# A change to a kernel

A Trainium2 kernel in Tile. Each change is traced through the code before it is run; then its result is given, and at the end why.

## The inputs

From the reference program:

~~~python
D_MODEL = 1024
BATCH = 1
SEQ = 512
DEPTH = 2
HEAD_DIM = 64
A_Q_HEADS = 8
A_KV_HEADS = 2
A_GROUP = A_Q_HEADS // A_KV_HEADS
WINDOW = 128
BLOCK = 128
B_HEADS = 8
A_WIDTH = A_Q_HEADS * HEAD_DIM
A_KV_WIDTH = A_KV_HEADS * HEAD_DIM
B_WIDTH = B_HEADS * HEAD_DIM
ATTN_WIDTH = A_WIDTH + B_WIDTH
ATTN_SPLITS = (A_WIDTH, A_KV_WIDTH, A_KV_WIDTH, B_WIDTH, B_WIDTH, B_WIDTH, B_HEADS, ATTN_WIDTH)
ATTN_IN = sum(ATTN_SPLITS)
REL_BUCKETS = 32
REL_MAX_EXACT = 16
REL_MAX_DIST = 128
LRU_WIDTH = D_MODEL
LRU_BLOCKS = 8
LRU_BLOCK_W = LRU_WIDTH // LRU_BLOCKS
CONV_WIDTH = 4
LRU_C = 8.0
N_ATTN_LAYERS = (DEPTH + 1) // 2
N_LRU_LAYERS = DEPTH // 2
EPS = 1e-6
NSA_HEADS = 8
NSA_GROUPS = 2
NSA_HPG = NSA_HEADS // NSA_GROUPS
CMP_LEN = 32
CMP_STRIDE = 16
CMP_HIDDEN = 256
SEL_BLK = 64
N_SEL = 16
WINDOW_2 = 512
DSA_HEADS = 8
DSA_KV_RANK = 128
IDX_HEADS = 8
IDX_DIM = 64
DSA_TOPK = 256
DIFF_HEADS = 8
DIFF_DIM = 64
D_FF = 4 * D_MODEL
NUM_BUCKETS = 32
MAX_DISTANCE = 128
def setup_inputs(seed=0):
    out = dict(first_inputs(seed))
    for name, value in second_inputs(seed + 1).items():
        if name != "x":
            out[name + "_2"] = value
    return out
def setup_inputs(seed=0):
    import zlib
    import numpy as np
    out = dict(_drawn_inputs(seed))
    spreads = {}
    factors = {'rel_bias': 8.0,
     'norm_g': 6.516,
     'ada_b': 2.855,
     'attn_sinks': 8.0,
     'attn_b_f': 3.394,
     'lru_conv_b': 4.838,
     'lru_b_a': 8.0,
     'lru_b_x': 8.0,
     'ada_b_2': 3.618,
     'nsa_pe_k_2': 8.0,
     'nsa_w1_k_2': 3.467,
     'nsa_w2_k_2': 3.543,
     'dsa_kv_norm_2': 8.0,
     'diff_subln_2': 8.0}
    for name, (base, spread) in spreads.items():
        noise = np.random.default_rng([zlib.crc32(name.encode()), seed]).standard_normal(out[name].shape)
        drawn = base * np.exp(spread * noise) if base else spread * noise
        out[name] = __import__('jax').numpy.asarray(drawn.astype(out[name].dtype))
    for name, factor in factors.items():
        out[name] = (out[name] * factor).astype(out[name].dtype)
    return out
~~~

## The kernel

This version passes the check below. Parts that the changes do not touch are left out, as marked.

~~~python
import math
from contextlib import ExitStack
import numpy as np
import concourse.bass as bass
import concourse.tile as tile
from concourse import mybir
from concourse._compat import with_exitstack
F32 = mybir.dt.float32
F32R = mybir.dt.float32r
AF = mybir.ActivationFunctionType
OP = mybir.AluOpType
AX = mybir.AxisListType
PSUM = bass.MemoryType.PSUM
DRAM = bass.MemoryType.DRAM
D = 1024
S = 512
KC = D // 128
NB = S // 128
# ... lines 19 to 28 left out
    return ((a, a + n),)
def _pair(base, j):
    return _t(base + j * 64, 64) + _t(base + (j + 4) * 64, 64)
def _weave(w, a):
    out, used = [], 0
    for i, x in enumerate(w):
        out.append(x)
        want = -(-(i + 1) * len(a) // len(w))
# ... lines 37 to 42 stand in the diff
    src, b = _ada_src(s)
    return [("c", src, _t(b + j * 128) + _t(b + D + j * 128), (s, j, k)) for j in range(KC) for k in range(2)]
def _ada_row(s):
    src, b = _ada_src(s)
    return [("r", src, _t(b + 2 * D + q * 256, 256), (s, q, k)) for q in range(4) for k in range(2)]
def _w(src, *tiles):
    return [("w", src, t, None) for t in tiles]
def _cols(src, start, n):
    return _w(src, *[_t(start + 128 * i) for i in range(n)])
def _tm(src, *groups):
    return [("t", src, g, k) for g in groups for k in range(2)]
def _out(src, k0, c, scale=None):
    return [("o", src, (k0 + g, half), scale) for half in range(2) for g in range(0, c, 2)]
def _mlp(l, s):
    items, k = [], 0
    for n, c in enumerate(MLP_CHUNKS):
        last = n == len(MLP_CHUNKS) - 1
        items += _cols(f"mlp_w1_2/{l}", 128 * k, c) + _out(f"mlp_w2_2/{l}", k, c, s if last else None)
        k += c
    return items
def _items():
    w = "attn_w_in/0"
    first = sum((_pair(0, j) for j in range(4)), ()) + _t(512, 256)
    c = _ada_cols(0)
    it = []
    for j in range(KC):
        it += c[2 * j:2 * j + 2] + [("k", w, first, j)]
    w0 = _tm(w, _t(2304, 8) + _t(1792, 252), _t(2044, 260)) + _cols(w, 1280, 4) + _cols(w, 768, 4)
# ... lines 71 to 77 stand in the diff
    w2 += _cols(w, 512, 2) + _cols(w, 768, 1) + _cols(w, 1024, 1)
    w2 += [("n", f"nsa_w1_{n}_2/0", (k, 4), 256) for n in "kv" for k in range(0, 16, 4)]
# ... lines 80 to 96 stand in the diff
    if kind == "o":
        return 2 * 512
    if kind == "n":
        return p[1] * extra
    return {"w": KC, "k": 1}.get(kind, KC // 2) * sum(b - a for a, b in p)
ITEMS = _items()
VECS = [("c", 8), ("c2", 8), ("ng", 16), ("adab", 6 * 16), ("cw", 32), ("cb", 8), ("ba", 8), ("bx", 8), ("lam", 8),
        ("fg", 8), ("lng", 32), ("lnb", 32), ("sub", 1), ("pek", 16), ("pev", 16), ("w2k", 128), ("w2v", 128)]
ROWS = [("fg", 1024), ("lng", 4096), ("lnb", 4096), ("gate", 6144), ("sink", 8), ("bf", 8), ("kvn", 128), ("lam", 256)]
# ... lines 106 to 112 left out
VOFF, NV = _offsets(VECS)
# ... lines 114 to 139 left out
def _arrays(i):
    def mat(src):
        name, l = src.split("/")
# ... lines 143 to 145 left out
    for kind, src, p, extra in ITEMS:
        if src == "uk_uv":
            a = np.concatenate([i["dsa_w_uk_2"][0].reshape(128, 512), i["dsa_w_uv_2"][0].reshape(128, 512)], axis=1)
        elif kind == "o":
            m = mat(src)
            if src.startswith(("attn", "ev")):
                m = m[swap]
            k, half = p
            a = m[k * 128:k * 128 + 256, half * 512:half * 512 + 512].reshape(2, 128, 512).transpose(1, 0, 2)
        elif kind == "n":
            a = mat(src)[p[0] * 128:(p[0] + p[1]) * 128].reshape(p[1], 128, extra).transpose(1, 0, 2)
        else:
            m = np.concatenate([mat(src)[:, a:b] for a, b in p], axis=1)
            a = m.reshape(KC, 128, m.shape[1]).transpose(1, 0, 2)
            if kind == "k":
# ... lines 161 to 196 left out
def tile_two_blocks(ctx: ExitStack, tc: tile.TileContext, A: dict, out: bass.AP, dbg=None):
    nc = tc.nc
    V, ACT, G, PE = nc.vector, nc.scalar, nc.gpsimd, nc.tensor
# ... lines 200 to 204 left out
    def tl(shape, tag, bufs=1, dt=F32):
        count[0] += 1
        return sb.tile(shape, dt, tag=tag, bufs=bufs, name=f"{tag}_{count[0]}")
    NPS = {"A": 4, "B": 2, "C": 2}
    def pt_(tag):
        count[0] += 1
        return pp.tile([128, 512], F32, tag=tag, bufs=NPS[tag], name=f"ps{tag}_{count[0]}")
    def buf(k, dt=F32):
        return tl([128, KC, S], f"P{k}", 1, dt)
    def new_h(k):
        return buf(k, F32R), buf(k + 1, F32R)
    def show(name, ap):
        if dbg is not None and name in dbg:
# ... lines 218 to 226 left out
    def vc(name, a=0, n=None):
        o, w = VOFF[name]
        return vec[:, o + a:o + (w if n is None else a + n)]
# ... lines 230 to 243 left out
    def small(n, tag="sm", bufs=8):
        return tl([128, n], f"{tag}{n}", bufs)
    def rsqrt(o, v):
        n = v.shape[-1]
        G.tensor_tensor(o, v, half_neg.to_broadcast([128, n]) if n > 1 else half_neg, OP.pow)
# ... lines 249 to 255 left out
    for it in ITEMS:
# ... lines 257 to 262 left out
    st = {"loaded": 0, "proc": 0, "acc": None, "go": False}
    raw, hl = {}, {}
    ready, released, done = [], set(), [False] * len(ITEMS)
# ... lines 266 to 280 left out
    def split(i):
        w = _width(ITEMS[i])
        kind, src, p, s = ITEMS[i]
# ... lines 284 to 292 left out
    def flush():
        while pend:
            pend.pop(0)()
    def ada(i):
        kind, src, p, (s, j, kh) = ITEMS[i]
# ... lines 298 to 314 left out
        if kind == "c":
            if j == 0:
                ada_col[s] = tl([128, 2, 8], "adac", 4)
            def fin():
                ps = pt_("C")
                for q in range(2):
                    PE.matmul(ps[:, q:q + 1], acc[:, q * 128:q * 128 + 128], ones[:, 0:1], start=True, stop=True)
                V.tensor_copy(ada_col[s][:, :, j], ps[:, 0:2])
        else:
# ... lines 324 to 326 left out
            def fin():
                ps = pt_("C")
                PE.matmul(ps[:, :256], ones, acc, start=True, stop=True)
                g = grow[s][:, j * 256:j * 256 + 256]
                V.scalar_tensor_tensor(g, ps[:, :256], 0.0 if s < 2 else 1.0, g, OP.add, OP.add)
        pend.append(fin)
    def first_ada(accs):
# ... lines 334 to 344 left out
        st["proc"] = i + 2
        load()
    class Weight:
        def __init__(self, i):
            self.i = i
            w = _width(ITEMS[i])
            if is_w[i]:
                k = {"w": KC, "t": 4, "o": 2, "k": 6}[ITEMS[i][0]]
# ... lines 353 to 357 left out
    def process():
        i = st["proc"]
        load()
        assert st["loaded"] > i and can(i), (i, ITEMS[i])
        if ITEMS[i][0] in "cr":
            ada(i)
            done[i] = True
        else:
            if is_w[i]:
                split(i)
                done[i] = True
            ready.append(i)
        st["proc"] = i + 1
        load()
    def ahead():
        while st["go"] and st["proc"] < len(ITEMS) and len(ready) < LOOK and st["loaded"] > st["proc"] and can(st["proc"]):
            process()
    def get():
        while not ready:
            process()
        w = Weight(ready.pop(0))
        ahead()
        return w
    def rel(w):
        if is_w[w.i]:
            released.add(word[w.i])
        else:
            done[w.i] = True
            load()
        ahead()
    def mm3(ps, lh, ll, rh, rl, start, stop):
        PE.matmul(ps, lh, rh, start=start, stop=False)
        PE.matmul(ps, lh, rl, start=False, stop=False)
        PE.matmul(ps, ll, rh, start=False, stop=stop)
    def fm_k(ps, w, h, k, t0=0, n=S):
        mm3(ps[:, t0:t0 + n], w.h[:, k, :], w.l[:, k, :], h[0][:, k, t0:t0 + n], h[1][:, k, t0:t0 + n], k == 0, k == KC - 1)
    def tm_half(ps, w, n, h, tb, kh):
        t = slice(tb * 128, tb * 128 + 128)
        for k in range(4):
            mm3(ps[:, :n], h[0][:, 4 * kh + k, t], h[1][:, 4 * kh + k, t], w.h[:, k, :n], w.l[:, k, :n],
                k + kh == 0, k + kh == 4)
    late, defer = [], []
    def run_late():
        while late:
            late.pop(0)()
    def run_deferred(n=None):
        for _ in range(len(defer) if n is None else n):
            defer.pop(0)()
    def fm_steps(h, ev):
        box = {}
        def a():
            n = len(defer)
# ... lines 410 to 416 stand in the diff
            rel(box["w"])
            late.append(lambda: ev(box["ps"]))
        return [a, b]
    def tm_steps(h, n, ev):
        box = {}
        def step(tb):
            def f():
                nd = len(defer)
                if tb == 0:
                    box["w"] = [get(), get()]
                ps = pt_("A")
                for kh in range(2):
                    tm_half(ps, box["w"][kh], n, h, tb, kh)
                    if tb == NB - 1:
                        rel(box["w"][kh])
                run_deferred(nd)
                late.append(lambda: ev(tb, ps))
# ... lines 434 to 442 left out
    def copy_to(dst, scale=None):
        def ev(ps):
            if scale is None:
                ACT.copy(dst, ps)
            else:
                ACT.mul(dst, ps, scale)
        return ev
    def rms(src, dst, eps):
        ss, v, rs = small(1), small(1), small(1)
        ACT.activation(dst, src, AF.Square, accum_out=ss)
# ... lines 453 to 468 stand in the diff
                    PE.transpose(ps[:, q * 256 + t * 128:q * 256 + t * 128 + 128],
                                 n[:, 2 * half + t, (2 * b + q) * 128:(2 * b + q) * 128 + 128], ident)
            for q in range(2):
                c = 2 * b + q
                f = tl([128, 512], "h32", 3)
                t = slice(half * 256, half * 256 + 256)
                ACT.activation(f[:, :256], ps[:, q * 256:q * 256 + 256], AF.Identity, bias=bc[:, c:c + 1], scale=sc[:, c:c + 1])
                if q == 0:
                    V.tensor_copy(h[0][:, c, t], f[:, :256])
                else:
                    ACT.copy(h[0][:, c, t], f[:, :256])
                V.tensor_tensor(h[1][:, c, t], f[:, :256], h[0].bitcast(F32)[:, c, t], OP.subtract)
# ... lines 481 to 483 left out
    def mod_cols(s, g, b=None):
        o, _ = VOFF["adab"]
        ab = vec[:, o + 16 * s:o + 16 * s + 16].rearrange("p (a b) -> p a b", a=2)
        t = tl([128, 2, 8], "adat", 2)
        V.tensor_tensor(t, ada_col[s], ab, OP.add)
        sc = tl([128, 2, 8], "modc", 2)
        V.tensor_scalar(sc[:, 1, :], t[:, 1, :], 1.0, None, OP.add)
        if b is None:
            V.tensor_copy(sc[:, 0, :], t[:, 0, :])
        else:
            u = small(8)
            V.tensor_tensor(u, sc[:, 1, :], b, OP.mult)
# ... lines 496 to 540 stand in the diff
        V.tensor_tensor(t, ps, grow[s][:, f], OP.mult)
        if alpha is None:
            V.tensor_tensor(x[:, tb, f], x[:, tb, f], t, OP.add)
        else:
            V.scalar_tensor_tensor(x[:, tb, f], x[:, tb, f], alpha, t, OP.mult, OP.add)
    def out_steps(s, y, k0, alpha):
        box = {}
        def step(half, tb):
            f, t = slice(half * 512, half * 512 + 512), slice(tb * 128, tb * 128 + 128)
            def go():
                if tb == 0:
                    box[half] = [get(), get()]
                ps = pt_("A")
                for k in range(4):
                    w = box[half][k // 2]
                    mm3(ps, y[0][:, k0 + k, t], y[1][:, k0 + k, t], w.h[:, k % 2, :], w.l[:, k % 2, :], k == 0, k == 3)
                    if tb == NB - 1 and k % 2:
                        rel(w)
                late.append(lambda: accumulate(s, tb, f, ps, alpha))
            return go
        return [step(half, tb) for half in range(2) for tb in range(NB)]
    def out_chunk(s, y, c, alpha):
        for half in range(2):
            pss = [pt_("A") for _ in range(NB)]
            for g in range(0, c, 2):
                w = get()
                for tb in range(NB):
                    t = slice(tb * 128, tb * 128 + 128)
                    for k in range(2):
                        mm3(pss[tb], y[0][:, g + k, t], y[1][:, g + k, t], w.h[:, k, :], w.l[:, k, :], g + k == 0, g + k == c - 1)
# ... lines 571 to 593 stand in the diff
        G.dma_start(t, row_ap(name, k * D, D))
        return t
    def affine(g, b):
        for tb in range(NB):
            G.tensor_tensor(x[:, tb, :], x[:, tb, :], g, OP.mult)
            if b is not None:
                G.tensor_tensor(x[:, tb, :], x[:, tb, :], b, OP.add)
    brow = [dr.tile([8, BAND], F32, name="brow0"), dr.tile([16, BL], F32, name="brow1")]
    brep = [dr.tile([8, 128, BAND], F32, name="brep0"), dr.tile([16, 128, BL], F32, name="brep1")]
    def bias_rows():
        oh, bsb = erow[0:33, 0:BAND + BL], erow[0:16, BAND + BL:2 * (BAND + BL)]
        parts = []
        for c0, n, o, w in ((0, 8, 0, BAND), (8, 16, BAND, 512), (8, 16, BAND + 512, BL - 512)):
            ps = pt_("A")
            PE.matmul(ps[:n, :w], tab[:, c0:c0 + n], oh[:, o:o + w], start=True, stop=True)
            parts.append((bsb[:n, o:o + w], ps[:n, :w]))
        def rest():
            for d, ps in parts:
                ACT.copy(d, ps)
            G.dma_start(brow[0], bsb[:8, :BAND])
            G.dma_start(brow[1], bsb[:16, BAND:])
        return rest
    def replicate(k):
        r0, w = brow[k][0:1, :], (BAND, BL)[k]
        G.dma_start(brep[k], bass.AP(tensor=r0.tensor, offset=r0.offset, ap=[[w, 8 + 8 * k], [0, 128], [1, w]]))
    def bias_pair(ha, hb, n=512):
        t = tl([128, 2, 512], "bias", 2)
        for k, h in enumerate((ha, hb)):
            b, w = (brep[0][h], BAND) if h < 8 else (brep[1][h - 8], BL)
            G.dma_start(t[:, k, :n], bass.AP(tensor=b.tensor, offset=b.offset + 127, ap=[[w - 1, 128], [1, n]]))
        return t
    def pipeline(units, fill=(), need=None):
        fill, n = list(fill), len(units)
        total, taken = len(fill), 0
        def pop(upto):
            nonlocal taken
            while taken < min(upto, total):
# ... lines 631 to 651 left out
        while taken < total:
# ... lines 653 to 655 left out
        PE.matmul(ps, q, k, start=True, stop=True)
    def softmax_front(segs, z, ps, m, l):
        for i, g in enumerate(segs):
# ... lines 659 to 665 left out
        ps = pt_("B")
# ... lines 667 to 669 left out
    def unit(segs, pv_blocks, coef=None, before=None, sums=None, finish=None):
# ... lines 671 to 684 left out
        def n_():
# ... lines 686 to 707 left out
    def dense_unit(qbs, q, k, v, before, pvo, coef=None, first=True, last=True, finish=None):
# ... lines 709 to 741 left out
        ps = pt_("B")
# ... lines 743 to 745 left out
        V.scalar_tensor_tensor(col0[:, 1, j:j + 1], ps[:, 1:2], one_b[:, j:j + 1], vc("ng", j, 1), OP.add, OP.mult)
# ... lines 747 to 796 left out
        ps = pt_("B")
        for tb in range(NB):
# ... lines 799 to 802 left out
    def ev_f(tb, ps):
        V.tensor_tensor(ftok[:, tb, :], ps[:, 0:8], bfrow, OP.add)
        ACT.copy(bv[:, tb, 0:252], ps[:, 8:260])
# ... lines 806 to 823 left out
    def forget_sums():
        softplus_neg(nlogf.rearrange("p a b -> p (a b)"), ftok.rearrange("p a b -> p (a b)"), 32)
        def sums():
# ... lines 827 to 846 left out
    def stage(j):
        def fin():
            ACT.copy(fa[:, j, :], pvs[j])
        return fin
    units = []
    for j in range(4):
        bt = {}
        def before(z, segs, j=j, bt=bt):
# ... lines 855 to 859 left out
        def sums(segs, m, l, j=j):
# ... lines 861 to 864 left out
        for u2 in range(2):
# ... lines 866 to 879 left out
            units.append(unit(segs, blocks, None, before, sums, stage(j) if u2 else None))
    fill = tm_steps(h, 260, ev_f)
    fill += tm_steps(h, 260, lambda tb, ps: ACT.copy(bv[:, tb, 252:512], ps[:, :260]))
    fill.append(forget_sums)
# ... lines 884 to 890 left out
    for j in range(4):
        fbt = {}
        def before(z, segs, j=j, fbt=fbt):
            if not fbt:
                t = tl([128, 2, 512], "bias", 2)
                G.dma_start(t, bass.AP(tensor=frow[0:1, :].tensor, offset=frow[0:1, :].offset + 2 * j * S,
                                       ap=[[0, 128], [S, 2], [1, S]]))
                fbt[0] = t
            for g in segs:
                b, o, n, qb = g["b"], g["o"], g["n"], g["qb"]
                G.tensor_scalar(z[:, b, o:o + n], fbt[0][:, b, :n], 1.0, nftot[:, qb, 2 * j + b:2 * j + b + 1], OP.mult, OP.add)
                G.tensor_tensor(z[:, b, o + n - 128:o + n], z[:, b, o + n - 128:o + n], cm, OP.add)
                g["bias"] = z[:, b, o:o + n]
        for qbs in QGROUPS:
            units.append(dense_unit(qbs, bq[:, j, :], bk[:, j, :], lambda b, kb, j=j: bv[:, kb, 128 * j + 64 * b:128 * j + 64 * b + 64],
# ... lines 906 to 908 left out
    def gated(c):
        def f():
            if not y:
                y.extend(new_h(0))
            t = tl([128, 512], "h32", 3)
# ... lines 914 to 917 left out
    for c in range(KC):
# ... lines 919 to 926 left out
    n1 = tl([128, NB, D], "acc")
    h = new_h(2)
    wax = [tl([128, 8, 128], "pt", 2) for _ in range(2)]
    for k in range(2):
        G.dma_start(wax[k].rearrange("p a b -> p (a b)"), A["lruw"][:, k * 1024:k * 1024 + 1024])
    sp4 = tl([128, 8], "sp4")
    softplus_neg(sp4, vc("lam"), 8)
    V.tensor_scalar(sp4, sp4, -4.0, None, OP.mult)
    hb = tl([128, 16], "hb")
    V.tensor_scalar(hb, vc("ba", 0, 16), 0.5, None, OP.mult)
    L = {}
    def lru_front(c):
        def ev(ps):
            if not L:
                L["hs"], t = buf(0), buf(1)
                L["a"], L["w"] = t[:, 0:4, :], t[:, 4:8, :]
                a = tl([128, NB, D], "acc")
                L["gx"] = a[:, 0:2, :].rearrange("p a b -> p (a b)").rearrange("p (t c) -> p t c", t=4)
# ... lines 945 to 951 stand in the diff
            def rest():
                pr, pi = pt_("B"), pt_("B")
                PE.matmul(pr, wax[0][:, c, :], xc, start=True, stop=True)
                PE.matmul(pi, wax[1][:, c, :], xc, start=True, stop=True)
                rt, t = xp[:, 512:1024], xp[:, 0:512]
                a, w, gx = (L[n][:, c % 4, :] for n in ("a", "w", "gx"))
                ACT.activation(rt, pr, AF.Tanh, bias=hb[:, c:c + 1], scale=0.5)
                it = tl([128, 512], "h32", 3)
                ACT.activation(it, pi, AF.Tanh, bias=hb[:, 8 + c:9 + c], scale=0.5)
                ACT.activation(t, rt, AF.Tanh, bias=sp4[:, c:c + 1], scale=sp4[:, c:c + 1])
                ACT.activation(a, rt, AF.Exp, bias=sp4[:, c:c + 1], scale=sp4[:, c:c + 1])
                V.scalar_tensor_tensor(gx, it, 1.0, xc, OP.add, OP.mult)
                ACT.activation(it, a, AF.Square)
                V.scalar_tensor_tensor(w, it, 1.0, t, OP.add, OP.mult)
            defer.append(rest)
        return ev
    def lru_scan(c4):
        def f():
            for c in range(c4, c4 + 4):
                ACT.activation(L["w"][:, c % 4, :], L["w"][:, c % 4, :], AF.Sqrt, scale=-0.25)
            for c in range(c4, c4 + 4):
# ... lines 973 to 985 stand in the diff
            lru_scan(0)()
        b()
        run_late()
    def lru_gate(c):
        def ev(ps):
            th = tl([128, 512], "h32", 3)
            ACT.activation(th, ps, AF.Tanh, scale=0.5)
            V.scalar_tensor_tensor(th, th, 1.0, ps, OP.add, OP.mult)
            V.scalar_tensor_tensor(L["hs"][:, c, :], L["hs"][:, c, :], 0.5, th, OP.mult, OP.mult)
        return ev
    for c in range(KC):
        a, b = fm_steps(h, lru_gate(c))
        a()
        if c == 0:
            lru_scan(4)()
        b()
        if c == KC - 1:
            y = new_h(2)
            for k in range(KC - 1):
                split_to(y, k, L["hs"][:, k, :])
        run_late()
    split_to(y, KC - 1, L["hs"][:, KC - 1, :])
    run(out_steps(1, y, 0, None))
    h = new_h(0)
# ... lines 1010 to 1015 left out
    def ev_first(tb, ps):
# ... lines 1017 to 1022 left out
        ACT.activation(gt[:, tb, :], ps[:, 200:224], AF.Tanh, scale=0.5)
        b6, mv, v = small(6), small(2), small(1)
# ... lines 1025 to 1028 left out
        rs = small(1)
        rsqrt(rs, v)
        V.scalar_tensor_tensor(ik2[:, 1, :], ps[:, 72:200], rs, kvn, OP.mult, OP.mult)
        def tr():
            pb = pt_("B")
            for q in range(2):
                PE.transpose(pb[:, q * 128:q * 128 + 128], ik2[:, q, :], ident)
            ACT.copy(ikT[:, tb * 128:tb * 128 + 128], pb[:, 0:128])
            ACT.copy(ckT[:, tb * 128:tb * 128 + 128], pb[:, 128:256])
        defer.append(tr)
    def iq_to(j):
        def ev(ps):
            if not B2:
# ... lines 1042 to 1059 stand in the diff
    nq, dq = fa[:, 0:4, :], fa[:, 4:8, :]
    iq, kh_ = fb[:, 0:4, :], fb[:, 4:8, :]
    V.tensor_scalar(gt, gt, 0.5, 0.5, OP.mult, OP.add)
    fm_group(h, [iq_to(2), iq_to(3)])
    ac = tl([128, NB, D], "acc")
    vh = ac[:, 0:2, :].rearrange("p a b -> p (a b)").rearrange("p (t c) -> p t c", t=NB)
    iscr = ac[:, 2:4, :].rearrange("p a b -> p (a b)")
    isc = {1: iscr[:, 0:256], 2: iscr[:, 256:640], 3: iscr[:, 640:1152]}
    rounds = []
    def top_round(qb, last):
        def f():
            m8 = small(8)
# ... lines 1072 to 1076 left out
    def index_steps():
        def step(qb, jp):
            n = 128 * qb + 128
            def f():
                pss = [pt_("A"), pt_("A")]
                for b in range(2):
                    qk(pss[b][:, :n], iq[halves(b), jp, qb * 128:qb * 128 + 128], ikT[halves(b), 0:n])
                def after():
                    for b in range(2):
                        t = tl([128, 512], "h32", 3)
                        ACT.activation(t[:, :n], pss[b][:, :n], AF.Relu)
# ... lines 1088 to 1092 left out
                    if jp == 3:
                        V.tensor_tensor(isc[qb][:, n - 128:n], isc[qb][:, n - 128:n], cm, OP.subtract)
                        for r in range(TOPK // 8):
                            rounds.append(top_round(qb, r == TOPK // 8 - 1))
                late.append(after)
            return f
        return [step(qb, jp) for qb in (3, 2, 1) for jp in range(4)]
    def top(n):
        for _ in range(min(n, len(rounds))):
            rounds.pop(0)()
    xw = {}
    def ev_window(name):
        def ev(ps):
# ... lines 1106 to 1110 left out
            for g in range(2):
                for a in range(2):
                    src = z[:, g, 16 * a:16 * a + 496].rearrange("p (n r t) -> p r n t", r=8, t=2)[:, :, :, 0]
                    G.tensor_tensor(xw[name][:, 8 * a:8 * a + 8, g, :], src,
                                    vc("pe" + name, 8 * a, 8)[:, :, None].to_broadcast([128, 8, NCMP]), OP.add)
        return ev
    idx = index_steps()
    for k, ev in enumerate((ev_window("k"), ev_window("v"), copy_to(ksT), copy_to(kwT))):
# ... lines 1119 to 1129 left out
    def compress(name):
        pss = [pt_("A"), pt_("A")]
# ... lines 1132 to 1148 left out
        ACT.activation(t, t, AF.Tanh, scale=math.sqrt(2.0 / math.pi))
        if name == "k":
            V.scalar_tensor_tensor(u, t, 1.0, u, OP.add, OP.mult)
            def fin():
                ps = pt_("C")
                for g in range(2):
                    for mt in range(2):
                        PE.matmul(ps[halves(g), 0:NCMP], vc("w2k", 64 * mt, 64), u[:, mt, g * NCMP:g * NCMP + NCMP],
                                  start=mt == 0, stop=mt == 1)
                V.tensor_scalar(kcT[:, 0:NCMP], ps[:, 0:NCMP], 0.5, None, OP.mult)
        else:
# ... lines 1160 to 1165 left out
            def fin():
                ps = pt_("C")
                for g in range(2):
                    for mt in range(2):
                        PE.matmul(ps[:, 64 * g:64 * g + 64], hv[:, mt, g].rearrange("p a b -> p (a b)"), vc("w2v", 64 * mt, 64),
                                  start=mt == 0, stop=mt == 1)
                V.tensor_scalar(vcr.rearrange("p a b -> p (a b)"), ps[:, 0:128], 0.5, None, OP.mult)
# ... lines 1173 to 1191 left out
        ps = pt_("A")
        PE.matmul(ps, ukv[:, jp * 128:jp * 128 + 128], ckT, start=True, stop=True)
        ACT.copy(kh_[:, jp, :], ps)
    for tb in range(NB):
        ps = pt_("A")
# ... lines 1197 to 1203 left out
    def compressed(qb):
        def f():
            t = slice(qb * 128, qb * 128 + 128)
            pss = [pt_("A"), pt_("A")]
# ... lines 1208 to 1210 left out
            def after():
# ... lines 1212 to 1227 left out
                def fin():
                    pb = pt_("B")
                    for b in range(2):
                        PE.transpose(pb[:, b * 128:b * 128 + 128], zt[:, 0, b * 128:b * 128 + 128], ident)
                    ACT.copy(pct[:, :, t], pb[:, 0:256].rearrange("p (a b) -> p a b", a=2))
                defer.append(fin)
            late.append(after)
# ... lines 1235 to 1239 left out
    run_deferred()
    y = []
    def finish_plain(c):
        def fin():
            if not y:
                y.extend(new_h(0))
            ACT.copy(y[0][:, c, :], pvs[c])
            V.tensor_tensor(y[1][:, c, :], pvs[c], y[0].bitcast(F32)[:, c, :], OP.subtract)
        return fin
    pvs.clear()
    units = []
    for hp in range(4):
        before = causal_bias(8 + hp, 12 + hp)
# ... lines 1253 to 1269 left out
        for qbs in QGROUPS:
            units.append(dense_unit(qbs, nq[:, hp, :], ksT, lambda b, kb: vs[:, kb, 64 * b:64 * b + 64], before, pvo, coef(1), qbs == QGROUPS[0], False))
            units.append(dense_unit(qbs, nq[:, hp, :], kwT, lambda b, kb: vw[:, kb, 64 * b:64 * b + 64], before, pvo, coef(2), False, False,
                                    tail(qbs)))
    tops = []
    while rounds:
        tops.append(rounds.pop(0))
    pipeline(units, tops)
    units = []
    for j in range(4):
        bt = {}
        def before(z, segs, j=j, bt=bt):
            if not bt:
                bt[0] = bias_pair(16 + 2 * j, 17 + 2 * j)
            for g in segs:
                b, o, n, qb = g["b"], g["o"], g["n"], g["qb"]
                g["bias"] = bt[0][:, b, 512 - n:512]
                if qb:
                    G.tensor_tensor(z[:, b, o:o + n], g["bias"], isc[qb], OP.add)
                    g["bias"] = z[:, b, o:o + n]
        for qbs in QGROUPS:
            units.append(dense_unit(qbs, dq[:, j, :], kh_[:, j, :], lambda b, kb, j=j: vh[:, kb, 128 * j + 64 * b:128 * j + 64 * b + 64],
                                    before, lambda b, qb, j=j: pv_out(4 + j, b, qb),
                                    finish=finish_plain(4 + j) if qbs == QGROUPS[-1] else None))
# ... lines 1294 to 1303 stand in the diff
                if not F:
                    F.extend(new_h(kf))
                t = tl([128, 512], "h32", 3)
                ACT.activation(t, ps, AF.Relu)
# ... lines 1308 to 1322 stand in the diff
            if not D4:
# ... lines 1324 to 1338 stand in the diff
    ac = tl([128, NB, D], "acc")
    for j in range(4):
        run(tm_steps(h, 256, lambda tb, ps, j=j: (ACT.copy if tb % 2 else V.tensor_copy)(ac[:, tb, 256 * j:256 * j + 256], ps[:, :256])))
    lbuf = tl([128, 512], "h32", 3)
    lrow = lbuf[:, 0:256].rearrange("p (a b) -> p a b", a=4)
    G.dma_start(lrow.rearrange("p a b -> p (a b)"), row_ap("lam", 0, 256))
    lsum = tl([128, 4], "lsum")
    for k in range(2):
        V.scalar_tensor_tensor(lbuf[:, 256 + 64 * k:320 + 64 * k], lrow[:, 2 * k, :], 1.0, lrow[:, 2 * k + 1, :], OP.mult, OP.mult,
                               accum_out=lsum[:, k:k + 1])
# ... lines 1349 to 1353 left out
    V.tensor_scalar(subc, vc("sub"), 1.0 - LAMBDA_INIT, None, OP.mult)
    pvs.clear()
    def diff_unit(hd, qbs, before, split_steps):
        u = {}
        segs = []
        for b in range(2):
            o = 0
            for qb in qbs:
                n = 128 * qb + 128
                segs.append(dict(b=b, o=o, n=n, qb=qb))
# ... lines 1364 to 1368 left out
        def s_():
            u["ps"] = [pt_("A"), pt_("A")]
# ... lines 1371 to 1374 left out
        def m_():
            u["m"], u["l"] = small(2 * m, "sg"), small(2 * m, "sg")
            softmax_front(segs, u["z"], u["ps"], u["m"], u["l"])
        def n_():
            r = small(2 * m, "sg")
# ... lines 1380 to 1382 left out
            for i in range(m):
                c = slice(segs[i]["o"], segs[i]["o"] + segs[i]["n"])
# ... lines 1385 to 1389 left out
        def v_():
            if hd not in pvs:
                pvs[hd] = pt_("C")
# ... lines 1393 to 1397 left out
            if qbs == QGROUPS[0]:
                run_deferred()
            if qbs == QGROUPS[-1]:
                ps = pvs[hd]
                o = tl([128, 512], "h32", 3)
                ss = small(4, "sg")
                for q in range(NB):
                    ACT.activation(o[:, q * 128:q * 128 + 128], ps[:, q * 128:q * 128 + 128], AF.Square, accum_out=ss[:, q:q + 1])
                V.tensor_scalar(ss, ss, 1.0 / 128, 1e-5, OP.mult, OP.add)
                rs = small(4, "sg")
                rsqrt(rs, ss)
                V.tensor_tensor(o.rearrange("p (a b) -> p a b", a=NB), ps.rearrange("p (a b) -> p a b", a=NB),
                                rs[:, :, None].to_broadcast([128, NB, 128]), OP.mult)
                def fin():
                    pb = pt_("B")
                    for q in range(NB):
                        PE.transpose(pb[:, q * 128:q * 128 + 128], o[:, q * 128:q * 128 + 128], ident)
                    ACT.activation(fa[:, hd, :], pb, AF.Identity, scale=subc)
                defer.append(fin)
        u.update(P=p_, S=s_, M=m_, N=n_, T=t_, V=v_)
        return u
    y = []
    def staged(c):
        def f():
            if not y:
                y.extend(new_h(2))
# ... lines 1424 to 1427 left out
        before = causal_bias(8 + 2 * hd, 9 + 2 * hd)
        units += [diff_unit(hd, qbs, before, None) for qbs in QGROUPS]
    fill = []
    for hd in range(2, 8):
        fill += fm_steps(h, qk_to(hd, "q", -0.125)) + fm_steps(h, qk_to(hd, "k", None))
    fill += [staged(c) for c in range(4)] + out_steps(4, y, 0, ALPHA)
    pipeline(units, fill)
    run_deferred()
# ... lines 1436 to 1439 left out
    def last_fin(tb, sums):
# ... lines 1441 to 1443 left out
        nm, ss, v, rs = small(1), small(1), small(1), small(1)
        V.scalar_tensor_tensor(nm, sums[:, 0:1], sums[:, 1:2], mneg, OP.add, OP.mult)
        junk = tl([128, D], "z", 4)
        ACT.activation(junk, xt, AF.Square, bias=nm, accum_out=ss)
        V.scalar_tensor_tensor(xt, xt, nm, last_rows[0], OP.add, OP.mult)
        V.tensor_scalar(v, ss, 1.0 / D, 1e-5, OP.mult, OP.add)
        rsqrt(rs, v)
        for q in range(2):
# ... lines 1452 to 1458 stand in the diff
    nc = bacc.Bacc("TRN2", target_bir_lowering=False, num_devices=1)
    aps = {n: nc.dram_tensor(f"in_{n}", s, F32, kind="ExternalInput").ap() for n, s in shapes.items()}
    o = nc.dram_tensor("out_0", (S, D), F32, kind="ExternalOutput").ap()
    return nc, aps, o
def kernel(**inputs):
    from concourse.bass_utils import run_bass_kernel_spmd
    arrays = {n: np.ascontiguousarray(a) for n, a in _arrays({n: np.asarray(a) for n, a in inputs.items()}).items()}
# ... lines 1466 to 1470 left out
~~~

## The check

Each version is built for the chip and then run in the instruction-level simulator with its race detector on. The run must end, and the outputs must be finite and agree with the reference within bounds. A version can fail by a data race, a semaphore race, a deadlock, NaN or inf, wrong values, a read of memory that it has not written, or a refusal by the build. The simulator fills memory that was never written with NaN and refuses most reads of bytes that still belong to an earlier tile. Tile gives a tile its slot at its first write; tiles of one tag take their slots in the order in which the code first writes them, while other ready work may be reordered; a deadlock over slots is found when the kernel is built. The race detector takes semaphore waits and drains, with what follows from them, as order. Queue order serves between TensorE's matmuls and transposes, except in the row-tile case below; on another engine it does not order a compute instruction's write after an earlier compute instruction's read, whatever the distance. It also counts as data races, when nothing orders them, two engines on one PSUM bank and 32-partition quadrant, reads included; two matmuls from different row tiles of one tiling mode into one bank and quadrant; and two Pool instructions in which different Q7 cores both read or both write the same 16 partitions, the cores being counted from each operand's start partition. A wait on an engine's compute instruction covers its earlier compute instructions. Most reads of SBUF or PSUM bytes last written under another tensor's name are refused, padding included.

## Change 1, to the kernel above

~~~diff
--- before.py
+++ after.py
@@ -37,6 +37,8 @@
         out += a[used:want]
         used = want
     return out + a[used:]
+def _after(n, w, a):
+    return w[:n] + _weave(w[n:], a)
 def _ada_src(s):
     return (f"ada_w/{s}", 0) if s < 2 else (f"ada_w_2/{(s - 2) // 2}", 3 * D * (s % 2))
 def _ada_cols(s):
@@ -71,7 +73,7 @@
     w0 += _w(w, *[_pair(2312, j) for j in range(4)]) + _cols(w, 2824, 4)
     it += _weave(w0, _ada_row(0) + _ada_cols(1) + _ada_cols(2)[:8])
     it += _out("attn_w_out/0", 0, 4) + _out("attn_w_out/0", 4, 4, 0)
-    it += _weave(_cols("lru_w_in/0", 0, 16), _ada_row(1) + _ada_cols(2)[8:])
+    it += _after(4, _cols("lru_w_in/0", 0, 16), _ada_row(1) + _ada_cols(2)[8:])
     it += _out("lru_w_out/0", 0, 4) + _out("lru_w_out/0", 4, 4, 1)
     w = "ev_w_in_2/0"
     w2 = _tm(w, _t(2456, 72) + _t(1816, 128) + _t(1280, 24)) + _cols(w, 1944, 4)
@@ -80,17 +82,17 @@
     w2 += _tm(w, _t(896, 128) + _t(1152, 128))
     w2 += [("n", "uk_uv", (0, 1), 1024)]
     w2 += _w(w, *[_pair(0, j) for j in range(4)]) + _cols(w, 1304, 4)
-    it += _weave(w2, _ada_row(2) + _ada_cols(3))
+    it += _after(4, w2, _ada_row(2) + _ada_cols(3))
     it += _out("ev_w_out_2/0", 0, 4) + _out("ev_w_out_2/0", 4, 4, 2)
     m = _mlp(0, 3)
-    it += _weave(m[:8], _ada_row(3)) + _weave(m[8:-4], _ada_cols(4) + _ada_cols(5)) + m[-4:]
+    it += _after(4, m[:8], _ada_row(3)) + _weave(m[8:-4], _ada_cols(4) + _ada_cols(5)) + m[-4:]
     w = "od_w_in_2/0"
     qk = [[_t(128 * h), _t(1024 + 128 * h)] for h in range(8)]
     w4 = _w(w, *(qk[0] + qk[1])) + _tm(w, *[_t(2048 + 256 * j, 256) for j in range(4)]) + _w(w, *sum(qk[2:], []))
-    it += _weave(w4, _ada_row(4))
+    it += _after(4, w4, _ada_row(4))
     it += _out("od_w_out_2/0", 0, 4) + _out("od_w_out_2/0", 4, 4, 4)
     m = _mlp(1, 5)
-    it += _weave(m[:8], _ada_row(5)) + m[8:]
+    it += _after(4, m[:8], _ada_row(5)) + m[8:]
     return it
 def _width(it):
     kind, src, p, extra = it
@@ -410,7 +412,7 @@
             box["w"], box["ps"] = get(), pt_("A")
             for k in range(4):
                 fm_k(box["ps"], box["w"], h, k)
-            run_deferred(n)
+            run_deferred(min(n, 2))
         def b():
             for k in range(4, KC):
                 fm_k(box["ps"], box["w"], h, k)
@@ -453,16 +455,25 @@
         V.tensor_scalar(v, ss, 1.0 / D, eps, OP.mult, OP.add)
         rsqrt(rs, v)
         V.tensor_scalar(dst, src, rs, None, OP.mult)
+    def std(o, ss, eps):
+        v = small(1)
+        G.tensor_scalar(v, ss, 1.0 / D, eps, OP.mult, OP.add)
+        rsqrt(o, v)
     def layer_norm(src, sums):
-        nm, ss, v, rs = small(1), small(1), small(1), small(1)
+        nm, ss, rs = small(1), small(1), small(1)
         V.scalar_tensor_tensor(nm, sums[:, 0:1], sums[:, 1:2], mneg, OP.add, OP.mult)
         junk = tl([128, D], "z", 4)
         ACT.activation(junk, src, AF.Square, bias=nm, accum_out=ss)
-        V.tensor_scalar(v, ss, 1.0 / D, 1e-5, OP.mult, OP.add)
-        rsqrt(rs, v)
-        V.tensor_scalar(src, src, nm, rs, OP.add, OP.mult)
-    def to_h(half, n, sc, bc, h):
-        for b in range(4):
+        std(rs, ss, 1e-5)
+        return lambda: V.tensor_scalar(src, src, nm, rs, OP.add, OP.mult)
+    def rms_to(dst, src, eps):
+        ss, rs = small(1), small(1)
+        junk = tl([128, D], "z", 4)
+        ACT.activation(junk, src, AF.Square, accum_out=ss)
+        std(rs, ss, eps)
+        return lambda: V.tensor_scalar(dst, src, rs, None, OP.mult)
+    def to_h(half, n, sc, bc, h, bs=range(4)):
+        for b in bs:
             ps = pt_("B")
             for q in range(2):
                 for t in range(2):
@@ -496,45 +507,6 @@
             V.tensor_tensor(sc[:, 0, :], t[:, 0, :], u, OP.add)
         V.tensor_tensor(sc[:, 1, :], sc[:, 1, :], g, OP.mult)
         return sc[:, 1, :], sc[:, 0, :]
-    def opening(s, n, h, g, b, pieces):
-        box = {}
-        def a():
-            flush()
-            box["m"] = mod_cols(s, g, b)
-            to_h(0, n, *box["m"], h)
-        def rest():
-            ws, pss = {}, {}
-            for half in range(2):
-                if half:
-                    to_h(1, n, *box["m"], h)
-                i = 0
-                while i < len(pieces):
-                    if pieces[i][0] == "tm":
-                        n_, e = pieces[i][1]
-                        if half == 0:
-                            ws[i] = [get(), get()]
-                        for tb in (2 * half, 2 * half + 1):
-                            ps = pt_("A")
-                            for kh in range(2):
-                                tm_half(ps, ws[i][kh], n_, h, tb, kh)
-                                if tb == NB - 1:
-                                    rel(ws[i][kh])
-                            e(tb, ps)
-                        i += 1
-                        continue
-                    js = [j for j in (i, i + 1) if j < len(pieces) and pieces[j][0] == "fm"]
-                    if half == 0:
-                        for j in js:
-                            ws[j], pss[j] = get(), pt_("A")
-                    for k in range(KC):
-                        for j in js:
-                            fm_k(pss[j], ws[j], h, k, half * 256, 256)
-                    if half:
-                        for j in js:
-                            rel(ws[j])
-                            pieces[j][1](pss[j])
-                    i += len(js)
-        return a, rest
     def accumulate(s, tb, f, ps, alpha):
         flush()
         t = tl([128, 512], "h32", 3)
@@ -571,23 +543,87 @@
                 rel(w)
             for tb in range(NB):
                 accumulate(s, tb, slice(half * 512, half * 512 + 512), pss[tb], alpha)
-    def out_last(y, k0, fin, mid=None):
+    def last_product(ws, y, k0, tb, half, sums, free):
+        f, t = slice(half * 512, half * 512 + 512), slice(tb * 128, tb * 128 + 128)
+        ps = pt_("A")
+        for k in range(4):
+            w = ws[2 * half + k // 2]
+            mm3(ps, y[0][:, k0 + k, t], y[1][:, k0 + k, t], w.h[:, k % 2, :], w.l[:, k % 2, :], k == 0, k == 3)
+            if free and k % 2:
+                rel(w)
+        V.tensor_tensor_reduce(x[:, tb, f], ps, x[:, tb, f], scale=1.0, scalar=0.0, op0=OP.add, op1=OP.add,
+                               accum_out=sums[:, half:half + 1])
+    def boundary(y, k0, norm, s, n, g, b, h, pieces):
+        flush()
+        m = mod_cols(s, g, b)
+        ws = [get() for _ in range(4)]
+        st["go"] = False
+        sums = [small(2) for _ in range(NB)]
+        after = {}
+        def prod(tb, half):
+            last_product(ws, y, k0, tb, half, sums[tb], tb == NB - 1)
+            if half:
+                after[tb] = norm(tb, sums[tb])
+        def prep(k):
+            while len(ready) < k:
+                process()
+        prod(0, 0)
+        prod(0, 1)
+        prod(1, 0)
+        after[0]()
+        prod(1, 1)
+        prod(2, 0)
+        after[1]()
+        prod(3, 0)
+        to_h(0, n, *m, h, (0, 1))
+        prep(1)
+        prod(2, 1)
+        to_h(0, n, *m, h, (2, 3))
+        prep(2)
+        after[2]()
+        prod(3, 1)
+        groups, i = [], 0
+        while i < len(pieces):
+            c = 1 if pieces[i][0] == "tm" else 2
+            groups.append((pieces[i][0], pieces[i:i + c]))
+            i += c
+        wss, pss = [], {}
+        for q, (kind, ps_) in enumerate(groups):
+            wss.append([get(), get()])
+            if q == 0:
+                prep(1)
+                after[3]()
+                prep(2)
+            group_half(kind, wss[q], pss.setdefault(q, []), [e for _, e in ps_], h, 0)
+            to_h(1, n, *m, h, (2 * q, 2 * q + 1))
+        st["go"] = True
+        for q, (kind, ps_) in enumerate(groups):
+            group_half(kind, wss[q], pss[q], [e for _, e in ps_], h, 1)
+    def group_half(kind, ws, pss, evs, h, half):
+        if kind == "tm":
+            n_, e = evs[0]
+            for tb in (2 * half, 2 * half + 1):
+                ps = pt_("A")
+                for kh in range(2):
+                    tm_half(ps, ws[kh], n_, h, tb, kh)
+                    if tb == NB - 1:
+                        rel(ws[kh])
+                e(tb, ps)
+            return
+        if not half:
+            pss += [pt_("A") for _ in ws]
+        for j, w in enumerate(ws):
+            for k in range(KC):
+                fm_k(pss[j], w, h, k, half * 256, 256)
+            if half:
+                rel(w)
+                evs[j](pss[j])
+    def out_last(y, k0, fin):
         ws = [get() for _ in range(4)]
         for tb in range(NB):
-            t = slice(tb * 128, tb * 128 + 128)
             sums = small(2)
             for half in range(2):
-                f = slice(half * 512, half * 512 + 512)
-                ps = pt_("A")
-                for k in range(4):
-                    w = ws[2 * half + k // 2]
-                    mm3(ps, y[0][:, k0 + k, t], y[1][:, k0 + k, t], w.h[:, k % 2, :], w.l[:, k % 2, :], k == 0, k == 3)
-                    if tb == NB - 1 and k % 2:
-                        rel(w)
-                V.tensor_tensor_reduce(x[:, tb, f], ps, x[:, tb, f], scale=1.0, scalar=0.0, op0=OP.add, op1=OP.add,
-                                       accum_out=sums[:, half:half + 1])
-                if tb == NB - 1 and half == 0 and mid is not None:
-                    mid()
+                last_product(ws, y, k0, tb, half, sums, tb == NB - 1)
             fin(tb, sums)
     def row(name, k):
         t = tl([128, D], "bias", 2)
@@ -945,7 +981,7 @@
             xp = tl([128, D], "z", 4)
             V.memset(xp[:, 0:3], 0.0)
             ACT.copy(xp[:, 3:515], ps)
-            xc = tl([128, 512], "h32", 3)
+            xc = L["hs"][:, c, :]
             V.tensor_scalar(xc, xp[:, 3:515], vc("cw", 24 + c, 1), vc("cb", c, 1), OP.mult, OP.add)
             for j in range(3):
                 V.scalar_tensor_tensor(xc, xp[:, j:j + 512], vc("cw", 8 * j + c, 1), xc, OP.mult, OP.add)
@@ -973,13 +1009,10 @@
                 V.tensor_tensor(L["gx"][:, c % 4, :], L["gx"][:, c % 4, :], L["w"][:, c % 4, :], OP.mult)
                 V.tensor_tensor_scan(L["hs"][:, c, :], L["a"][:, c % 4, :], L["gx"][:, c % 4, :], 0.0, OP.mult, OP.add)
         return f
-    op_a, op_b = opening(1, n1, h, vc("ng", 8, 8), None, [("fm", lru_front(0)), ("fm", lru_front(1))])
-    def fin(tb, sums):
-        rms(x[:, tb, :], n1[:, tb, :], 1e-6)
-    out_last(y, 4, fin, op_a)
-    op_b()
+    boundary(y, 4, lambda tb, sums: rms_to(n1[:, tb, :], x[:, tb, :], 1e-6), 1, n1, vc("ng", 8, 8), None, h,
+             [("fm", lru_front(c)) for c in range(4)])
     show("x1", x.rearrange("p a b -> p (a b)"))
-    for c in range(2, KC):
+    for c in range(4, KC):
         a, b = fm_steps(h, lru_front(c))
         a()
         if c == 4:
@@ -1042,18 +1075,8 @@
                 B2["fa"], B2["fb"] = buf(2), buf(3)
             ACT.copy(B2["fb"][:, j, :], ps)
         return ev
-    op_a, op_b = opening(2, x, h, vc("fg"), None, [("tm", (224, ev_first)), ("fm", iq_to(0)), ("fm", iq_to(1))])
-    def fin(tb, sums):
-        rms_in_place(tb)
-    def rms_in_place(tb):
-        ss, v, rs = small(1), small(1), small(1)
-        junk = tl([128, D], "z", 4)
-        ACT.activation(junk, x[:, tb, :], AF.Square, accum_out=ss)
-        V.tensor_scalar(v, ss, 1.0 / D, 1e-6, OP.mult, OP.add)
-        rsqrt(rs, v)
-        V.tensor_scalar(x[:, tb, :], x[:, tb, :], rs, None, OP.mult)
-    out_last(y, 4, fin, op_a)
-    op_b()
+    boundary(y, 4, lambda tb, sums: rms_to(x[:, tb, :], x[:, tb, :], 1e-6), 2, x, vc("fg"), None, h,
+             [("tm", (224, ev_first)), ("fm", iq_to(0)), ("fm", iq_to(1))])
     affine(row("fg", 0), None)
     show("x3", x.rearrange("p a b -> p (a b)"))
     fa, fb = B2["fa"], B2["fb"]
@@ -1294,10 +1317,10 @@
     pipeline(units, out_steps(2, y, 0, ALPHA))
     show("y2h", y[0].bitcast(F32).rearrange("p a b -> p (a b)"))
     def ln_fin(tb, sums):
-        layer_norm(x[:, tb, :], sums)
+        return layer_norm(x[:, tb, :], sums)
     def ln_cols(k):
         return vc("lng", 8 * k, 8), vc("lnb", 8 * k, 8)
-    def mlp(s, k, kh, kf, y, fin, nxt):
+    def mlp(s, k, kh, kf, y):
         h, F = new_h(kh), []
         def ev_f(c):
             def ev(ps):
@@ -1308,15 +1331,13 @@
                 V.tensor_tensor(t, t, t, OP.mult)
                 split_to(F, c, t)
             return ev
-        op_a, op_b = opening(s, x, h, *ln_cols(k), [("fm", ev_f(c)) for c in range(4)])
-        out_last(y, 4, ln_fin, op_a)
-        op_b()
+        boundary(y, 4, ln_fin, s, x, *ln_cols(k), h, [("fm", ev_f(c)) for c in range(4)])
         affine(row("lng", k), row("lnb", k))
         for n, c in enumerate(MLP_CHUNKS):
             fm_group(h, [ev_f(t) for t in range(4 if n == 0 else 0, c)])
             if n < len(MLP_CHUNKS) - 1:
                 out_chunk(s, F, c, ALPHA if n == 0 else None)
-        out_last(F, 0, fin, nxt)
+        return F
     D4 = {}
     def qk_to(c, which, scale):
         def ev(ps):
@@ -1324,15 +1345,10 @@
                 D4["q"], D4["k"] = buf(0), buf(1)
             copy_to(D4[which][:, c, :], scale)(ps)
         return ev
-    h4 = {}
-    def op4_a():
-        h4["h"] = new_h(2)
-        h4["a"], h4["b"] = opening(4, x, h4["h"], *ln_cols(1), [("fm", qk_to(0, "q", -0.125)), ("fm", qk_to(0, "k", None)),
-                                                                ("fm", qk_to(1, "q", -0.125)), ("fm", qk_to(1, "k", None))])
-        h4["a"]()
-    mlp(3, 0, 2, 0, y, ln_fin, op4_a)
-    h = h4["h"]
-    h4["b"]()
+    y = mlp(3, 0, 2, 0, y)
+    h = new_h(2)
+    boundary(y, 0, ln_fin, 4, x, *ln_cols(1), h, [("fm", qk_to(0, "q", -0.125)), ("fm", qk_to(0, "k", None)),
+                                                  ("fm", qk_to(1, "q", -0.125)), ("fm", qk_to(1, "k", None))])
     affine(row("lng", 1), row("lnb", 1))
     show("x5", x.rearrange("p a b -> p (a b)"))
     fa, fb = D4["q"], D4["k"]
@@ -1452,7 +1468,8 @@
             f = slice(q * 512, q * 512 + 512)
             V.scalar_tensor_tensor(xt[:, f], xt[:, f], rs, last_rows[1][:, f], OP.mult, OP.add)
             nc.sync.dma_start(out[tb * 128:tb * 128 + 128, f], xt[:, f])
-    mlp(5, 2, 0, 2, y, last_fin, None)
+    y = mlp(5, 2, 0, 2, y)
+    out_last(y, 0, last_fin)
 _OUT = (1, S, D)
 def _build(shapes):
     import concourse.bacc as bacc
~~~

### Trace

1. Hunks in diff order.
 - `_after(n, w, a)`: keeps the first n items of a weight list unwoven, then weaves the rest.
 - `_items`: `_after(4, ...)` for the `lru_w_in`, `w2`, both `m[:8]` and `w4` lists; item order only.
 - `fm_steps.a`: `run_deferred(n)` becomes `run_deferred(min(n, 2))`; touches the list `defer`.
 - `std`, `layer_norm`, `rms_to`: statistics moved to Pool; the final scale is returned as a lambda. Tags `sm1`, `z`.
 - `to_h`: new argument `bs`, PSUM tag B.
 - `opening` removed; `boundary`, `last_product` and `group_half` added. PSUM tags A and B, weights, `sums` (`sm2`).
 - `lru_front`: `xc` is now `L["hs"][:, c, :]` (tag P0) in place of an `h32` tile.
 - LRU call site: four `lru_front` pieces in `boundary`, loop now `range(4, KC)`.
 - The other call sites (attention layer 2, MLPs, layer 4, end) use `boundary`; `mlp` returns `F`.

2. Item order. `boundary` takes `ws = [get() for _ in range(4)]`, then sets `st["go"] = False`, then `prep(1)` and `prep(2)`. After the four "o" items the list holds four weights: four "w" for `lru_w_in`, two "t" and two "w" for `w2`, four "w" for the MLPs and `w4`. `prep` thus meets no "c" or "r" item. `prod(3,0)` comes before the first `prep` and releases `ws[0]` and `ws[1]` through `free and k % 2`, so two holders are free. `can` is left out, so the exact capacity is not shown; nothing printed contradicts it.

3. Projection order in `boundary`: prod(0,0), (0,1), (1,0), after[0], (1,1), (2,0), after[1], (3,0), to_h half 0, (2,1), after[2], (3,1). Does `to_h(0, ...)` read tokens before they are normalised? It reads n blocks 0 and 1, written by `after[0]()` and `after[1]()` before it. Half 1 needs blocks 2 and 3; `after[3]()` runs at q = 0 before `to_h(1, ...)`. Each `after[tb]` is set at half 1, before its use. Closed.

4. PSUM tag A has 4 slots. With four fm pieces, group 0 takes two and group 1 two in half 0, and all four stay live until half 1. The eight projection tiles were consumed before that by `V.tensor_tensor_reduce`. In half 1 no new A tile is asked for. For the tm group, two tiles are evacuated per half beside two fm tiles. No slot cycle.

5. Small tiles. `layer_norm` takes nm, ss, rs and v from `sm1` (8 slots): four per block. `after[0]` is issued before norm(1), `after[1]` before norm(2), `after[2]` before norm(3), so no slot cycle arises on `sm1`. Pool `tensor_scalar` on SBUF `[128, 1]` operands is legal; both input and output are in SBUF. Pool reads `ss` written by ScalarE, a dependency that Tile tracks.

6. `xc` in `L["hs"]`. `L["hs"], t = buf(0), buf(1)` reuse P0 and P1, which held `y` (`y.extend(new_h(0))`). Is `y` still being read? The evs run only in `group_half(..., 1)`, after prod(3,1), the last read of `y`. The buffer is F32, as the old tile was, so the matmul operands match. `lru_scan` then overwrites `hs[:, c, :]`; this is safe only if `rest` for that c has already read `xc`. That ordering depends on the deferred list.

7. Trip through the deferred list. Each `ev` in `lru_front` ends with `defer.append(rest)`. `boundary` calls evs 0, 1 (group 0) and 2, 3 (group 1), all in its last loop. Neither `boundary` nor `group_half` calls `run_deferred`. On leaving `boundary`, `defer` holds at least rest(0), rest(1), rest(2), rest(3).

8. First loop trip, c = 4. `a()` sets `n = len(defer)` = 4, does half of the weight, then `run_deferred(min(n, 2))`: rest(0) and rest(1) only. The next lines are `if c == 4:` and `lru_scan(0)()`. Is rest(2) run anywhere between? `get()`, `rel` and `ahead` handle weights, `flush` handles `pend`, and `run_late` comes only after `b()`. No printed line does. Had an older entry been in front in `defer`, even fewer rests would have run.

9. What `lru_scan(0)` reads. Its first loop is `for c in range(c4, c4 + 4)`: `ACT.activation(L["w"][:, c % 4, :], L["w"][:, c % 4, :], AF.Sqrt, scale=-0.25)`. For c = 0 and 1, `w` was written by `V.scalar_tensor_tensor(w, it, 1.0, t, ...)` in rest(0) and rest(1). For c = 2 the operand is `t[:, 6, :]` of the new P1 tile. Its only writer is rest(2), which is issued at c = 5. Rows 6 and 7 of that tile are therefore never written before the read.

10. Could the bytes be valid under another name? P1 last held the second half of the attention `y`; the new tile from `buf(1)` has a new name, so a read of those bytes under it is refused. The next loop of the scan also reads `gx` and `a` for c = 2, 3, equally unwritten; these come after the Sqrt.

11. Did the earlier arrangement depend on the full drain? There the opening had two pieces; c = 2 ran both rests, c = 3 ran rest(2), c = 4 ran rest(3), so all four preceded `lru_scan(0)`. With four pieces and a limit of two, the count falls short by two.

12. Tracing order. Tile tracks dependencies only on accesses already traced, so it does not hold the scan for a later rest(2). Rather, rest(2) is ordered after the scan. No wait cycle arises: each of the four `z` tiles used by xp 0..3 is released by its own rest, the fifth xp comes after rest(0) in code order, and c = 5 runs rest(2) and rest(3).

13. Remaining places. The four `tr` steps of `ev_first` are drained two per `fm_steps`. How `fm_group` paces them is left out, but the two pieces iq_to(2) and iq_to(3) give 2 + 2. The MLP evs defer nothing. `out_last` at the end keeps the same products.

14. Weighing. Slots, PSUM and item order close on the printed lines. The certain fault, independent of schedule, is the ScalarE Sqrt over `L["w"][:, 2, :]` at c = 4 before any write. The simulator should refuse this read of bytes still belonging to the earlier P1 tile, before wrong values can reach an output. The forecast is a read of unwritten memory.

Verdict before the run: it reads memory that it has not written, or goes out of bounds (chance of passing: 3 in 100).

### Result

The version read memory that it had not written, or went out of bounds.

~~~text
RuntimeError: Attempt to read data for sbuf tensor P1_610_3240 (id: 431) accessed memory that's potentially conflicting with
  - P1_470_2506 (line 209, id: 326)
~~~

## Trying a fix

Steps 8 and 9 found it: the refused tensor P1_610_3240 fits `buf(1)` in `lru_front`, still holding bytes of P1_470_2506, likely the earlier `y` half. A repair must issue rest(0) to rest(3) before `lru_scan(0)`; draining there holds whatever the count, unlike moving the scan to c = 5.

~~~diff
--- before.py
+++ after.py
@@ -1017,4 +1017,5 @@
         a()
         if c == 4:
+            run_deferred()
             lru_scan(0)()
         b()
~~~

At c = 4 the capped call issues rest(0) and rest(1), and the added drain issues rest(2) and rest(3), so `w`, `a`, `gx` and `xc` are finished before the scan. Later trips leave one entry each, and rest(7) runs in the first gate step before `lru_scan(4)`. Four rests meet at one step, but each frees its `z` tile and takes B tiles in order. A second fault in the untested boundaries remains the main risk. Chance of passing: 82 in 100.

The patched version passed the check.

The run confirms that the order of rests and scan was at fault; it was not run on a chip. The drain cures it and gives up the cap of two at c = 4, where four rests meet.

Issuing every pending `rest` is right at c = 4, where none after rest(3) is queued; what a repair needs is rest(0) to rest(3) before `lru_scan(0)`. Had the scan been moved to c = 5 without the drain, rest(4) would be pending after `a()` and would have to follow the scan, because it overwrites slot 0. No printed place needs the same mend.

## Why change 1 failed

The deciding rule comes from the check and the message: most reads of SBUF or PSUM bytes last written under another tensor's name are refused. Before the change, the uncapped drain in `fm_steps` put the writers first in code order, which Tile then kept.

A chip would be harmed by the failing version's own order: the scan would use stale values, and would overwrite `L["hs"][:, 2, :]` before rest(2) reads it as `xc` (not run).

The trace in hindsight. Steps 7 to 9 decided it, and step 11's recount holds.

Step 1 is false in "end": the end of the kernel calls `out_last`, not `boundary`. Its "statistics moved to Pool" is too wide: only the step with `1.0 / D` and `eps` moved, while the sum of squares stays on ScalarE and `nm` on VectorE.

Step 3 is false in "(3,0), to_h half 0, (2,1)": only b = 0, 1 come before prod(2,1); b = 2, 3 come after it. Step 4 is false in "two tiles are evacuated per half beside two fm tiles": in half 0 the fm tiles are requested only at q = 1, after the tm group.

Step 9 is false in "Its only writer is rest(2)": rest(6) writes the same row later, since the index is `c % 4`; no rest writes it before the read, so the finding stands.

Steps 2 (`can`, and `MLP_CHUNKS` for the MLP count) and 13 (`fm_group`) rest on left-out lines, so step 14's "close on the printed lines" is too wide for the item order. The patched version's pass closes these doubts for the simulator. Step 10's identity of the old P1 tile stays likely, the message giving only its name. No second fault showed.

To carry over. When a change caps how many deferred steps run per call, or queues more of them beforehand, count those run before each consumer, and also check that none that reuses its slots runs ahead of it.
